# A change to a kernel

A Trainium2 kernel in Tile for eight cores. Each change is traced through the code before it is run; then its result is given, and at the end why.

## The inputs

From the reference program:

~~~python
D_MODEL = 2048
BATCH = 1
SEQ = 256
DEPTH = 1
CTX_LEN = 256
GRID_W = 64
D_CONV = D_MODEL // 2
CONV_WIDTH = 31
CONV_PAD = (CONV_WIDTH - 1) // 2
D_HGRN = D_MODEL // 2
HGRN_HEAD_DIM = 128
HGRN_HEADS = D_HGRN // HGRN_HEAD_DIM
HGRN_CHUNK = 64
D_FF = 4 * D_MODEL
N_MOD = 6
EPS = 1e-6
D_IN = 5 * D_HGRN + 2 * D_CONV + 2 * D_MODEL
kernel_name = 'hybrid_conformer_hgrn2_diffusion_block'
_drawn_inputs = setup_float32
def setup_float32(seed: int = 0) -> dict:
    key = jax.random.key(0)
    ks = jax.random.split(key, 24)
    f32 = jnp.float32
    def nrm(k, shape, scale):
        return jax.random.normal(k, shape, f32) * scale
    def gain(k, shape):
        return 1.0 + 0.05 * jax.random.normal(k, shape, f32)
    return {
        'x': nrm(ks[0], (BATCH, SEQ, D_MODEL), 1.0),
        'c': nrm(ks[1], (BATCH, D_MODEL), 1.0),
        'ctx': nrm(ks[2], (BATCH, CTX_LEN, D_MODEL), 1.0),
        'c_ctx': nrm(ks[3], (D_MODEL,), 1.0),
        'w_mod': nrm(ks[4], (DEPTH, D_MODEL, N_MOD * D_MODEL), 0.5 * D_MODEL ** -0.5),
        'b_mod': nrm(ks[5], (DEPTH, N_MOD * D_MODEL), 0.02),
        'norm_pre_mix': gain(ks[6], (DEPTH, D_MODEL)),
        'norm_post_mix': gain(ks[7], (DEPTH, D_MODEL)),
        'norm_pre_mlp': gain(ks[8], (DEPTH, D_MODEL)),
        'norm_post_mlp': gain(ks[9], (DEPTH, D_MODEL)),
        'w_in': nrm(ks[10], (DEPTH, D_MODEL, D_IN), D_MODEL ** -0.5),
        'conv_dw_w': nrm(ks[11], (DEPTH, CONV_WIDTH, D_CONV), CONV_WIDTH ** -0.5),
        'conv_dw_b': nrm(ks[12], (DEPTH, D_CONV), 0.02),
        'conv_ln_g': gain(ks[13], (DEPTH, D_CONV)),
        'conv_ln_b': nrm(ks[14], (DEPTH, D_CONV), 0.02),
        'conv_pw_w': nrm(ks[15], (DEPTH, D_CONV, D_MODEL), D_CONV ** -0.5),
        'hgrn_lb_logits': nrm(ks[16], (2, DEPTH + 1, D_HGRN), 0.5),
        'hgrn_norm_g': gain(ks[17], (DEPTH, D_HGRN)),
        'hgrn_out_w': nrm(ks[18], (DEPTH, D_HGRN, D_MODEL), D_HGRN ** -0.5),
        'w_out': nrm(ks[19], (DEPTH, D_MODEL, D_MODEL), D_MODEL ** -0.5),
        'mlp_w1': nrm(ks[20], (DEPTH, D_MODEL, D_FF), D_MODEL ** -0.5),
        'mlp_w2': nrm(ks[21], (DEPTH, D_FF, D_MODEL), D_FF ** -0.5),
    }
def setup_float32(seed=0):
    import zlib
    import numpy as np
    out = dict(_drawn_inputs(seed))
    spreads = {}
    factors = {'ctx': 5.557,
     'c_ctx': 6.981,
     'norm_pre_mix': 3.022,
     'norm_post_mix': 3.584,
     'norm_pre_mlp': 3.554,
     'norm_post_mlp': 3.82,
     'conv_dw_b': 20.792,
     'conv_ln_g': 23.655,
     'conv_ln_b': 61.48,
     'hgrn_lb_logits': 6.371,
     'hgrn_norm_g': 5.442}
    for name, (base, spread) in spreads.items():
        noise = np.random.default_rng([zlib.crc32(name.encode()), seed]).standard_normal(out[name].shape)
        drawn = base * np.exp(spread * noise) if base else spread * noise
        out[name] = __import__('jax').numpy.asarray(drawn.astype(out[name].dtype))
    for name, factor in factors.items():
        out[name] = (out[name] * factor).astype(out[name].dtype)
    return out
def setup_inputs():
    return {k: jnp.asarray(v).astype(jnp.bfloat16) for k, v in setup_float32(0).items()}
~~~

## The kernel

This version passes the check below. Parts that the changes do not touch are left out, as marked.

~~~python
import ml_dtypes
import numpy as np
from concourse import bass, mybir
BF = mybir.dt.bfloat16
F32 = mybir.dt.float32
U16 = mybir.dt.uint16
ALU = mybir.AluOpType
AF = mybir.ActivationFunctionType
ET = mybir.EngineType
GROUPS = [list(range(8))]
EPS = 1e-6
LEVELS = (1, 2, 4, 8, 16, 32, 64)
def input_shard_spec():
    return {}
def _constants():
    p = np.arange(128)
    ident = np.eye(128)
    stacked = (p[:, None] % 64 == np.arange(64)[None, :]).astype(float)
    masks = [ident]
    for b in LEVELS:
        masks.append(((p[:, None] // (2 * b) == p[None, :] // (2 * b)) & (p[:, None] // b != p[None, :] // b)).astype(float))
    sel = np.zeros((128, 2, 32))
    for h in range(2):
        sel[p, h, h * 16 + p % 16] = 1.0
    same = (p[:, None] % 16 == p[None, :] % 16).astype(float)
    cat = lambda parts: np.concatenate(parts, 1).astype(ml_dtypes.bfloat16)
    return cat([ident, stacked]), cat(masks), cat([sel.reshape(128, 64), same])
def kernel(tc, ins, outs):
    nc = tc.nc
    with tc.manual_schedule(engines={ET.PE, ET.Activation, ET.DVE, ET.SP}):
        _body(tc, nc, ins, outs[0])
def _body(tc, nc, ins, out):
    v, s, g, pe, sp = nc.vector, nc.scalar, nc.gpsimd, nc.tensor, nc.sync
    tabs = [nc.inline_tensor(t, name=f"tab{n}") for n, t in enumerate(_constants())]
    x, ctx = ins["x"], ins["ctx"]
    w_mod, w_in = ins["w_mod"], ins["w_in"]
    with (
        tc.sbuf_pool(name="w", bufs=1) as wp,
        tc.sbuf_pool(name="a", bufs=1) as ap,
        tc.psum_pool(name="ps", bufs=6) as pp,
    ):
        def ps(name, shape=(128, 512), dt=F32, tag="p"):
            return pp.tile(list(shape), dt, name=name, tag=tag, **({} if tag == "p" else {"bufs": 1}))
        KB = 1024
        place = {}
        def region(start, *names):
            at = start
            for nm, size in names:
                place[nm] = at
                at += size
        region(0, ("Tf", 2 * KB), ("Tr", 2 * KB), *[(f"T{z}{2 << n}", max(32, 1024 >> n)) for n in range(7) for z in "fr"],
               ("sg_ff0", KB), ("sg_fb0", KB), ("sg_ff1", KB), ("sg_fb1", KB),
               ("fc0", KB), ("fc1", KB), ("ec0", KB), ("ec1", KB), ("kc0", KB), ("kc1", KB),
               *[(f"XY{n}", KB) for n in range(10)])
        region(64 * KB, ("fa0", 4 * KB), ("fa1", 4 * KB))
        region(72 * KB, ("t1", 2 * KB), ("t2", 2 * KB))
        region(40 * KB, ("ym0", 4 * KB), ("ym1", 4 * KB))
        region(76 * KB, ("ys0", 4 * KB), ("ys1", 4 * KB), ("at0", 2 * KB), ("at1", 2 * KB))
        region(108 * KB, ("sqj", 4 * KB), ("sqd", 4 * KB))
        region(124 * KB, ("ht", 16 * KB))
        region(124 * KB, ("vec", 4 * KB), ("wide0", 3 * KB), ("x10", KB), ("x11", KB), ("h20", KB), ("h21", KB), ("yg0", KB),
               ("yg1", KB), ("wide3", KB), ("rl", 2 * KB))
        def sb(name, shape, dt=F32, **kw):
            if name in place:
                return wp.tile(list(shape), dt, name=name, offset=place[name])
            return ap.tile(list(shape), dt, name=name, **kw)
        def gather(dst, src, stream):
            with tc.collective(replica_groups=GROUPS, shared_outs=[dst[:]], sems=1, stream=stream) as cc:
                inc = cc.remote_dma_broadcast_einops(dst[:], src, remote_sem=cc.sems[0], repeat="R p f -> S p R f")
                cc.wait_inc(cc.sems[0], inc, acquire=[dst[:]])
        ra = sb("ra", [32, 128], BF)
        s.dma_start(out=ra[0:16, :], in_=ins["c"][0, :].rearrange("(a b) -> a b", b=128))
        s.dma_start(out=ra[16:32, :], in_=ins["c_ctx"][:].rearrange("(a b) -> a b", b=128))
        ct0 = sb("ct0", [128, 192], BF)
        s.dma_start(out=ct0[:], in_=tabs[0][:, :])
# ... lines 76 to 78 left out
        sel, same = ct[:, 0:64].rearrange("p (j t) -> p j t", j=2), ct[:, 64:192]
        xr = wp.tile([128, 4, 2048], BF, name="xr", offset=0)
        wm1 = wp.tile([128, 16, 512], BF, name="wm1", offset=16 * KB)
        wi = {}
        off = 32 * KB
        for nm, wdt in (("ff", 128), ("fb", 128), ("q", 128), ("i", 128), ("cg", 128), ("cv", 128), ("g", 128),
                        ("gc", 256), ("gh", 256)):
            wi[nm] = wp.tile([128, 16, wdt], BF, name="wi_" + nm, offset=off)
            off += 16 * wdt * 2
        wm2 = wp.tile([128, 16, 768], BF, name="wm2", offset=76 * KB)
        wm3 = wp.tile([128, 16, 256], BF, name="wm3", offset=100 * KB)
        wpw = wp.tile([128, 8, 256], BF, name="wpw", offset=108 * KB)
        wo = wp.tile([128, 8, 256], BF, name="wo", offset=112 * KB)
        wout = wp.tile([128, 2, 2048], BF, name="wout", offset=116 * KB)
        sync = mybir.DependencyInfo(mybir.DependencyClass.Sync, mybir.DependencyReason.DATA)
        chain = []
        def load(out_, in_, after=None, lag=None):
            d = sp.dma_start(out=out_, in_=in_).ins
            if after is not None:
                tc.add_manual_dep(d, after.name, sync)
            if lag is not None:
                tc.add_manual_dep(d, chain[-lag].name, sync)
            chain.append(d)
        def load_k(out_, in_, parts, between=0, **kw):
            step = out_.shape[1] // parts
            for n in range(parts):
                load(out_[:, n * step:(n + 1) * step, :], in_[:, n * step:(n + 1) * step, :], **kw)
                if between:
                    fill(between)
        for t in range(2):
            load(xr[:, t, :], x[0, t * 128:t * 128 + 128, :])
        pid = sp.partition_id()
        def wmod_cols(chunk):
            return w_mod[0, :, bass.ds(pid * 256 + chunk * 2048, 256)].rearrange("(k p) n -> p k n", p=128)
        offs = {"i": 0, "ff": 1024, "fb": 2048, "q": 3072, "g": 4096}
        def load_wi(nm, parts=2, **kw):
            t = wi[nm]
            if nm in offs:
                load_k(t, w_in[0, :, bass.ds(pid * 128 + offs[nm], 128)].rearrange("(k p) n -> p k n", p=128), parts, **kw)
            elif nm in ("cv", "cg"):
                base = 5120 if nm == "cv" else 6144
                for h in range(2):
                    load(t[:, :, h * 64:(h + 1) * 64],
                         w_in[0, :, bass.ds(pid * 64 + base + h * 512, 64)].rearrange("(k p) n -> p k n", p=128),
                         lag=kw["lag"])
            else:
                base = 7168 if nm == "gc" else 9216
                load_k(t, w_in[0, :, bass.ds(pid * 256 + base, 256)].rearrange("(k p) n -> p k n", p=128), parts, **kw)
# ... lines 127 to 129 left out
        def load_mod_rows(dst, h):
            sp.dma_start(out=dst, in_=rowed(ins["b_mod"][0, bass.ds(pid * 256 + h * 2048, 256)]))
        def load_gain_rows(dst, nm):
            sp.dma_start(out=dst, in_=rowed(ins[nm][0, bass.ds(pid * 256, 256)]))
# ... lines 134 to 136 left out
        for h in range(2):
            for kh in range(2):
                load(wm1[:, kh * 8:kh * 8 + 8, h * 256:(h + 1) * 256], wmod_cols(h)[:, kh * 8:kh * 8 + 8, :])
        rb = sb("rb", [28, 128], BF)
        v.memset(rb[:], 0.0)
        cw = ins["conv_dw_w"]
        hh, hv = bass.ds(pid * 64, 64), bass.ds(pid * 64 + 512, 64)
        small = [lambda: sp.dma_start(out=rb[23:27, :],
                                      in_=ins["hgrn_lb_logits"][:, :, bass.ds(pid * 128, 128)].rearrange("a b n -> (a b) n")),
                 lambda: sp.dma_start(out=rb[0:16, 0:64], in_=cw[0, 0:31:2, hh]),
                 lambda: sp.dma_start(out=rb[0:15, 64:128], in_=cw[0, 1:31:2, hh]),
                 lambda: sp.dma_start(out=rb[16:20, 64:128], in_=cw[0, 12:19:2, hv]),
                 lambda: sp.dma_start(out=rb[16:19, 0:64], in_=cw[0, 13:18:2, hv])]
        for n, nm in enumerate(("conv_dw_b", "conv_ln_g", "conv_ln_b")):
            small.append(lambda n=n, nm=nm: sp.dma_start(out=rb[20 + n:21 + n, 0:64], in_=ins[nm][0:1, hh]))
            small.append(lambda n=n, nm=nm: sp.dma_start(out=rb[20 + n:21 + n, 64:128], in_=ins[nm][0:1, hv]))
        small.append(lambda: sp.dma_start(out=rb[27:28, :], in_=ins["hgrn_norm_g"][0:1, bass.ds(pid * 128, 128)]))
        for h in range(4):
            small.append(lambda h=h: load_mod_rows(rbn[2 + 2 * h:4 + 2 * h, :], 2 + h))
        for n, nm in enumerate(("norm_post_mix", "norm_pre_mlp", "norm_post_mlp")):
            small.append(lambda n=n, nm=nm: load_gain_rows(rbn[10 + 2 * n:12 + 2 * n, :], nm))
        def fill(n):
            for _ in range(min(n, len(small))):
                small.pop(0)()
        gcw = w_in[0, :, bass.ds(pid * 256 + 7168, 256)].rearrange("(k p) n -> p k n", p=128)
        for n in range(4):
            load(wi["gc"][:, n * 4:n * 4 + 4, :], gcw[:, n * 4:n * 4 + 4, :], lag=4)
            fill(2)
        mhalf = sb("mhalf", [128, 2])
        v.memset(mhalf[:], -0.5)
        epst = sb("epst", [128, 1])
        v.memset(epst[:], EPS)
        g8 = sb("g8", [128, 4, 2])
        v.memset(g8[:], 1.0)
        warm = sb("warm", [128, 1])
        s.activation(warm[:], epst[:], AF.Sigmoid)
        rst = sb("rst", [128, 4])
        ssq = sb("ssq", [128, 2, 4])
        dg = sb("dg", [128, 4, 128], BF)
        junk = sb("junk", [128, 256], BF)
        sqj = sb("sqj", [128, 1024], BF)
        sqd = sb("sqd", [128, 1024], BF)
        def square_sum(t):
            v.scalar_tensor_tensor(sqd[:], xr[:, t, 0:1024], 1.0, xr[:, t, 0:1024], ALU.mult, ALU.mult,
                                   accum_out=ssq[:, 0, t:t + 1])
            s.activation(sqj[:], xr[:, t, 1024:2048], AF.Square, accum_out=ssq[:, 1, t:t + 1])
        def token_scale(w):
            sl = slice(2 * w, 2 * w + 2)
            v.tensor_tensor(rst[:, sl], ssq[:, 0, sl], ssq[:, 1, sl], ALU.add)
            v.tensor_scalar(rst[:, sl], rst[:, sl], 1.0 / 2048, EPS, ALU.mult, ALU.add)
            last = g.tensor_tensor(rst[:, sl], rst[:, sl], mhalf[:, 0:2], ALU.pow)
            for t in (2 * w, 2 * w + 1):
                v.tensor_scalar(dg[:, t, :], ident, rst[:, t:t + 1], None, ALU.mult)
            return last.ins
        square_sum(0)
        pc = ps("pc", (128, 32), BF)
        pe.transpose(pc[:], ra[:], ident[0:32, 0:32])
        sgc_ = sb("sgc_", [128, 32])
# ... lines 195 to 204 left out
        v.tensor_copy(cm1[:], prm[:])
        pm = ps("pm", (128, 2, 2, 2))
        def mod1(h):
            for b in range(2):
                for k in range(16):
                    pe.matmul(pm[:, h, b, :], lhsT=wm1[:, k, h * 256 + b * 128:h * 256 + b * 128 + 128], rhs=sct[:, k, :],
                              start=k == 0, stop=k == 15)
# ... lines 212 to 214 left out
        def transpose_pair(w, kp, tag="p"):
            px = ps("px", tag=tag)
            for kk in range(2):
                k = kp * 2 + kk
                for t in range(2):
                    pe.matmul(px[:, kk * 256 + t * 128:kk * 256 + (t + 1) * 128],
                              lhsT=xr[:, w * 2 + t, k * 128:(k + 1) * 128], rhs=dg[:, w * 2 + t, :], start=True, stop=True)
            return px
        xp = [transpose_pair(0, kp, "p" if kp < 5 else ("Zf", "Zr")[kp - 5]) for kp in range(4)]
        mod1(1)
        m1s = sb("m1s", [128, 2, 2, 2])
        v.tensor_tensor(m1s[:].rearrange("p h b w -> p (h b) w"), pm[:].rearrange("p h b w -> p (h b) w"),
                        cm1[:, 0:4].unsqueeze(2).to_broadcast([128, 4, 2]), ALU.add)
        v.scalar_tensor_tensor(m1s[:, 1], m1s[:, 1], 1.0, cm1[:, 4:6].unsqueeze(2).to_broadcast([128, 2, 2]),
                                          ALU.add, ALU.mult)
        mcol = sb("mcol", [128, 8, 8])
        xp += [transpose_pair(0, kp, "p" if kp < 5 else ("Zf", "Zr")[kp - 5]) for kp in range(4, 7)]
        gather(mcol, m1s[:].rearrange("p h b w -> p (h b w)"), "m1")
        mc = mcol[:].rearrange("p r (h b w) -> p r h b w", h=2, b=2)
        for t in (2, 3):
            load(xr[:, t, :], ctx[0, t % 2 * 128:t % 2 * 128 + 128, :], lag=3)
            fill(2)
        load_wi("q", lag=3, between=2)
        load_wi("ff", lag=3, between=2)
        load_wi("fb", lag=3, between=2)
        load(mk[:].rearrange("p a b -> p (a b)"), tabs[1][:, :])
        for nm in ("cg", "cv", "i", "g", "gh"):
            load_wi(nm, lag=3, between=2)
        for h in range(2):
            load(wpw[h * 64:(h + 1) * 64],
                 ins["conv_pw_w"][0, h * 512:(h + 1) * 512, bass.ds(pid * 256, 256)].rearrange("(k p) n -> p k n", p=64), lag=3)
        load(wo[:], ins["hgrn_out_w"][0, :, bass.ds(pid * 256, 256)].rearrange("(k p) n -> p k n", p=128), lag=3)
        for h in range(3):
            load_k(wm2[:, :, h * 256:(h + 1) * 256], wmod_cols(2 + h), 4, lag=4)
        load(ct[:], tabs[2][:, :])
        load_k(wout, ins["w_out"][0, bass.ds(pid * 256, 256), :].rearrange("(k p) n -> p k n", p=128), 2, lag=3)
        xo = sb("xo", [128, 2, 256], BF)
        for ch in range(8):
            sp.dma_start(out=xo[ch * 16:(ch + 1) * 16, :, :],
                         in_=x[0].rearrange("(j t) f -> t j f", j=2)[bass.ds(pid * 16, 16), :, ch * 256:(ch + 1) * 256])
        ht = sb("ht", [128, 16, 512], BF)
        def modulate_pair(px, w, kp):
            for kk in range(2):
                k = kp * 2 + kk
                sl = ht[:, k, w * 256:(w + 1) * 256]
                src_, sc_, sh_ = px[:, kk * 256:(kk + 1) * 256], mc[:, kp, 1, kk, w:w + 1], mc[:, kp, 0, kk, w:w + 1]
                if k % 2:
                    s.activation(sl, src_, AF.Identity, scale=sc_, bias=sh_)
                else:
                    v.tensor_scalar(sl, src_, sc_, sh_, ALU.mult, ALU.add)
        xp.append(transpose_pair(0, 7))
        for kp in range(8):
            modulate_pair(xp[kp], 0, kp)
# ... lines 268 to 272 left out
        with tc.issue_after(x_scaled):
# ... lines 274 to 276 left out
            g.memset(uv[:], 0.0)
        class Proj:
            def __init__(self, nm, w=0, blk=0):
                self.t, self.k, self.nm, self.w, self.blk = ps("p_" + nm), 0, nm, w, blk
            def go(self, n=16):
                for k in range(self.k, self.k + n):
                    rhs = ht[:, k, self.w * 256:(self.w + 1) * 256]
                    pe.matmul(self.t[:, 0:256], lhsT=wi[self.nm][:, k, self.blk * 128:(self.blk + 1) * 128], rhs=rhs,
                              start=k == 0, stop=k == 15)
                self.k += n
                return self.t[:, 0:256]
        gate = {nm: sb("gate_" + nm, [128, 2, 256], BF) for nm in ("gc", "gh")}
        def gates(nm, pieces):
            both = [Proj(nm, blk=b) for b in range(2)]
            for _ in range(pieces):
                for b in range(2):
                    both[b].go(16 // pieces)
            for b in range(2):
                s.activation(gate[nm][:, b, :], both[b].t[:, 0:256], AF.Sigmoid)
        gates("gc", 8)
        square_sum(2)
        square_sum(3)
        token_scale(1)
        for kp in range(8):
            modulate_pair(transpose_pair(1, kp), 1, kp)
        pr = ps("pr", (128, 28), BF)
        pe.transpose(pr[:], rb[:], ident[0:28, 0:28])
        cols = sb("cols", [128, 28])
        v.tensor_copy(cols[:], pr[:])
        lbd = sb("lbd", [128, 2])
        lb = sb("lb", [128, 2])
        olb = sb("olb", [128, 2])
        lv = cols[:, 23:27].rearrange("p (a b) -> p a b", b=2)
        v.tensor_tensor(lbd[:], lv[:, :, 0], lv[:, :, 1], ALU.subtract)
        s.activation(lb[:], lbd[:], AF.Sigmoid)
        v.tensor_scalar(olb[:], lb[:], -1.0, 1.0, ALU.mult, ALU.add)
        g.tensor_tensor(dgc[:], stacked.unsqueeze(1).to_broadcast([128, 20, 64]),
                        cols[:, 0:20].unsqueeze(2).to_broadcast([128, 20, 64]), ALU.mult)
        pq = Proj("q").go()
        sq = sb("sq", [128, 256])
        s.activation(sq[:], pq, AF.Sigmoid)
        q = sb("q", [128, 256])
        v.scalar_tensor_tensor(q[:], pq, 128.0 ** -0.5, sq[:], ALU.mult, ALU.mult)
        kst = sb("kst", [128, 2, 256], BF)
        def context_keys(d, pf):
            nm = ("ff", "fb")[d]
            sg = sb(f"sg_{nm}1", [128, 256])
            s.activation(sg[:], pf, AF.Sigmoid)
            fc = sb(f"fc{d}", [128, 256])
            ec = sb(f"ec{d}", [128, 256])
            kc = sb(f"kc{d}", [128, 256])
            src = sg[:][:, rev] if d == 0 else sg[:]
            g.tensor_scalar(fc[:], src, olb[:, d:d + 1], lb[:, d:d + 1], ALU.mult, ALU.add)
            g.tensor_scalar(kc[:], fc[:], -1.0, 1.0, ALU.mult, ALU.add)
            def finish():
                v.memset(ec[:, 0:1], 1.0)
                v.tensor_tensor_scan(ec[:, 1:256], fc[:, 0:255], zer[:, 0:255], 1.0, ALU.mult, ALU.add)
                o_ = kst[:, d, :][:, rev] if d == 0 else kst[:, d, :]
                v.scalar_tensor_tensor(o_, kc[:], 1.0, ec[:], ALU.mult, ALU.mult)
            return finish
# ... lines 337 to 361 left out
        XY = [sb(f"XY{n}", [128, 2, 256], BF) for n in range(10)]
        sto = sb("sto", [128, 2, 128], BF)
        def level(li):
            B = (LEVELS + (128,))[li]
            n = 256 // (2 * B)
            xy = XY[1 + li]
            zin = Zf[:].rearrange("p c (n h b) -> p (c n) h b", h=2, b=B)[:, :, 1, :]
            s.copy(xy[:].rearrange("p c (n h b) -> p (c n) h b", h=2, b=B)[:, :, 1, :], zin)
            tt = Ts[li][0][:].rearrange("p c (n h) -> p (c n) h", h=2)[:, :, 0:1].to_broadcast([128, 2 * n, B])
            v.tensor_tensor(zin, zin, tt, ALU.mult)
            for c in range(2):
                zin = Zr[:, c, :][:, rev].rearrange("p (n h b) -> p n h b", h=2, b=B)[:, :, 0, :]
                s.copy(xy[:, c, :].rearrange("p (n h b) -> p n h b", h=2, b=B)[:, :, 0, :], zin)
            zin = Zr[:].rearrange("p c (n h b) -> p (c n) h b", h=2, b=B)[:, :, 1, :]
            tt = Ts[li][1][:].rearrange("p c (n h) -> p (c n) h", h=2)[:, :, 0:1].to_broadcast([128, 2 * n, B])
            v.tensor_tensor(zin, zin, tt, ALU.mult)
        def scores(n):
            t = ps("sc", (128, 2, 128))
            for sj in range(2):
                tj = 1 - sj if n == 8 else sj
                pe.matmul(t[:, sj, :], lhsT=XY[n][:, 1, sj * 128:(sj + 1) * 128], rhs=XY[n][:, 0, tj * 128:(tj + 1) * 128],
                          start=True, stop=True)
            if n == 8:
                v.tensor_copy(sto[:], t[:])
            else:
                m = mk[:, n, :].bitcast(U16).unsqueeze(1).to_broadcast([128, 2, 128])
                v.copy_predicated(std[:], m, t[:])
        def conv_inputs(cvs, scg):
            for lo in range(2):
                g.tensor_tensor(uh[lo * 64:lo * 64 + 64, :, 15 - lo:79 - lo], cvs[0:64].rearrange("p (r c) -> p r c", c=64),
                                scg[0:64, :].rearrange("p (r c) -> p r c", c=64), ALU.mult)
            for lo in range(2):
                g.tensor_tensor(uv[64 - lo * 64:128 - lo * 64, 3 - lo:7 - lo, :],
                                cvs[64:128].rearrange("p (r c) -> p r c", c=64),
                                scg[64:128, :].rearrange("p (r c) -> p r c", c=64), ALU.mult)
        kk_ = sb("kk_", [128, 256])
        def diagonal():
            g.tensor_tensor(kk_[:], Tf[:, 0, :], Tf[:, 1, :], ALU.add)
            g.tensor_scalar(XY[0][:, 1, :], kk_[:], -1.0, 2.0, ALU.mult, ALU.add)
            g.tensor_copy(XY[0][:, 0, :], q[:])
        vt = sb("vt", [128, 4, 128], BF)
        class Values:
            def __init__(self, h):
                self.h, self.t = h, ps("pv", (128, 2, 128))
            def go(self, t):
                for k in range(16):
                    pe.matmul(self.t[:, t, :], lhsT=ht[:, k, (self.h * 2 + t) * 128:(self.h * 2 + t + 1) * 128],
                              rhs=wi["i"][:, k, :], start=k == 0, stop=k == 15)
            def out(self):
                s.copy(vt[:, self.h * 2:self.h * 2 + 2, :], self.t[:])
        level(0)
        pfbc = Proj("fb", w=1).go()
        pcg_ = Proj("cg")
        pcg_.go(8)
        scores(1)
        finish_b = context_keys(1, pfbc)
        level(1)
        pcg = pcg_.go(8)
        scores(2)
        level(2)
        scg = sb("scg", [128, 256])
        s.activation(scg[:], pcg, AF.Sigmoid)
        pcv_ = Proj("cv")
        pcv_.go(8)
        scores(3)
        level(3)
        pcv = pcv_.go(8)
        cvs = sb("cvs", [128, 256])
        s.copy(cvs[:], pcv)
        conv_inputs(cvs, scg)
        scores(4)
        level(4)
        va = Values(0)
        va.go(0)
        scores(5)
        level(5)
        va.go(1)
        va.out()
        scores(6)
        pch, pcw = ps("pch"), ps("pcw")
        for k in range(8):
            pe.matmul(pch[0:64, 0:256], lhsT=dgc[:, k, :], rhs=uh[:, :, 2 * k:2 * k + 64], start=k == 0, stop=False)
        level(6)
        scores(7)
        for k in range(8, 16):
            pe.matmul(pch[0:64, 0:256], lhsT=dgc[:, k, :], rhs=uh[:, :, 2 * k:2 * k + 64], start=False, stop=k == 15)
        for k in range(4):
            pe.matmul(pcw[64:128, 0:256], lhsT=dgc[:, 16 + k, :], rhs=uv[:, 2 * k:2 * k + 4, :], start=k == 0, stop=k == 3)
        us = sb("us", [128, 256], BF)
        level(7)
        s.activation(us[64:128], pcw[64:128, 0:256], AF.Identity, bias=cols[64:128, 20:21])
        v.tensor_scalar(us[0:64], pch[0:64, 0:256], cols[0:64, 20:21], None, ALU.add)
        s.copy(XY[9][:, 0, :], Zf[:, 0, :])
        s.copy(XY[9][:, 1, :], Zr[:, 0, :][:, rev])
        scores(8)
        vb = Values(1)
        vb.go(0)
        put = ps("put", (128, 2, 128), BF, tag="Zf")
        bst = sb("bst", [128, 2, 6])
        for tj in range(2):
            pe.transpose(put[:, tj, :], us[:, tj * 128:(tj + 1) * 128], ident)
            v.bn_stats(bst[:, tj, :], put[:, tj, :])
        bsa = sb("bsa", [128, 8, 12])
        gather(bsa, bst[:].rearrange("p a b -> p (a b)"), "u")
        finish_b()
        diagonal()
        vb.go(1)
        vb.out()
        scores(0)
        pk = ps("pk", (128, 2, 2, 128), BF)
        for d in range(2):
            for t in range(2):
                pe.transpose(pk[:, d, t, :], kst[:, d, t * 128:(t + 1) * 128], ident)
        kt_ = sb("kt_", [128, 2, 2, 128], BF)
        s.copy(kt_[:], pk[:])
        pg_ = Proj("g")
        pg_.go(4)
        pst = ps("pst", (128, 2, 128))
        for d in range(2):
            for t in range(2):
                pe.matmul(pst[:, d, :], lhsT=kt_[:, d, t, :], rhs=vt[:, 2 + t, :], start=t == 0, stop=t == 1)
        st0 = sb("st0", [128, 2, 128], BF)
        s.copy(st0[:], pst[:])
        pg_.go(4)
        po = ps("po", (128, 2, 128), tag="Zr")
        for tj in range(2):
            tsl = slice(tj * 128, tj * 128 + 128)
            pe.matmul(po[:, tj, :], lhsT=XY[9][:, 0, tsl], rhs=st0[:, 0, :], start=True, stop=False)
            pe.matmul(po[:, tj, :], lhsT=XY[9][:, 1, tsl], rhs=st0[:, 1, :], start=False, stop=False)
            pe.matmul(po[:, tj, :], lhsT=std[:, tj, :], rhs=vt[:, tj, :], start=False, stop=False)
            pe.matmul(po[:, tj, :], lhsT=sto[:, 1 - tj, :], rhs=vt[:, 1 - tj, :], start=False, stop=True)
        pg = pg_.go(8)
        oss = sb("oss", [128, 2])
        ors = sb("ors", [128, 2])
        on = sb("on", [128, 2, 128], BF)
        for tj in range(2):
            s.activation(junk[:, 0:128], po[:, tj, :], AF.Square, accum_out=oss[:, tj:tj + 1])
        mv = sb("mv", [128, 2, 2])
        lrs = sb("lrs", [128, 2])
        un = sb("un", [128, 2, 128], BF)
        bsc = sb("bsc", [128, 2, 8, 6])
        v.tensor_copy(bsc[:].rearrange("p t r f -> p r t f"), bsa[:].rearrange("p r (t f) -> p r t f", t=2))
        for tj in range(2):
            v.bn_aggr(mv[:, tj, :], bsc[:, tj].rearrange("p r f -> p (r f)"))
        v.tensor_scalar(lrs[:], mv[:, :, 1], EPS, None, ALU.add)
        g.tensor_tensor(lrs[:], lrs[:], mhalf[:, 0:2], ALU.pow)
        sgg = sb("sgg", [128, 256])
        s.activation(sgg[:], pg, AF.Sigmoid)
        gg = sb("gg", [128, 256])
        pun = ps("pun", (128, 256), BF)
        pot = ps("pot", (128, 256), BF)
        for tj in range(2):
            v.tensor_scalar(un[:, tj, :], put[:, tj, :], mv[:, tj, 0:1], lrs[:, tj:tj + 1], ALU.subtract, ALU.mult)
        v.tensor_scalar(ors[:], oss[:], 1.0 / 128, EPS, ALU.mult, ALU.add)
        g.tensor_tensor(ors[:], ors[:], mhalf[:, 0:2], ALU.pow)
        both = [Proj("gh", blk=b) for b in range(2)]
        both[0].go(4)
        for tj in range(2):
            pe.transpose(pun[:, tj * 128:(tj + 1) * 128], un[:, tj, :], ident)
        both[0].go(12)
        zsg = sb("zsg", [128, 256])
        zl = sb("zl", [128, 256])
        zs = sb("zs", [128, 256], BF)
        s.activation(zsg[:], pun[:], AF.Sigmoid, scale=cols[:, 21:22], bias=cols[:, 22:23])
        v.tensor_scalar(zl[:], pun[:], cols[:, 21:22], cols[:, 22:23], ALU.mult, ALU.add)
        v.scalar_tensor_tensor(zs[:], zl[:], 1.0, zsg[:], ALU.mult, ALU.mult)
        za = sb("za", [128, 8, 256], BF)
        gather(za, zs[:], "z")
        for tj in range(2):
            v.tensor_scalar(on[:, tj, :], po[:, tj, :], ors[:, tj:tj + 1], None, ALU.mult)
        for tj in range(2):
            pe.transpose(pot[:, tj * 128:(tj + 1) * 128], on[:, tj, :], ident)
        v.scalar_tensor_tensor(gg[:], pg, cols[:, 27:28], sgg[:], ALU.mult, ALU.mult)
        os_ = sb("os_", [128, 256], BF)
        v.tensor_tensor(os_[:], pot[:], gg[:], ALU.mult)
        oa = sb("oa", [128, 8, 256], BF)
        gather(oa, os_[:], "o")
        both[1].go(16)
        for b in range(2):
            s.activation(gate["gh"][:, b, :], both[b].t[:, 0:256], AF.Sigmoid)
        s.activation(warm[:], gate["gh"][:, 1, 255:256], AF.Sqrt)
        w1 = wp.tile([128, 16, 1024], BF, name="w1", offset=0)
        for fg in range(2):
            load_k(w1[:, :, fg * 512:(fg + 1) * 512],
                   ins["mlp_w1"][0, :, bass.ds(pid * 1024 + fg * 512, 512)].rearrange("(k p) n -> p k n", p=128), 8, lag=4)
        load_k(wm3, wmod_cols(5), 4, lag=4)
        prn = ps("prn", (128, 16), BF)
        pe.transpose(prn[:], rbn[:], ident[0:16, 0:16])
        cm = sb("cm", [128, 16])
        v.tensor_copy(cm[:], prn[:])
        v.tensor_copy(g8[:, 0, :], cm[:, 10:12])
        v.tensor_copy(g8[:, 2:4, :], cm[:, 12:16].rearrange("p (a b) -> p a b", b=2))
        m2c = sb("m2c", [128, 4, 2])
        vec = sb("vec", [128, 4, 256])
        def mod2_columns(w, c0, n):
            t = ps("pm2", (128, 2 * n))
            for f in range(2 * n):
                for k in range(16):
                    pe.matmul(t[:, f:f + 1], lhsT=w[:, k, f * 128:(f + 1) * 128], rhs=sct[:, k, 0:1], start=k == 0, stop=k == 15)
            mine = m2c[:, c0:c0 + n, :]
            v.tensor_tensor(mine.rearrange("p a b -> p (a b)"), t[:], cm[:, 2 + 2 * c0:2 + 2 * (c0 + n)], ALU.add)
            if c0 <= 2 < c0 + n:
                v.tensor_scalar(m2c[:, 2, :], m2c[:, 2, :], 1.0, None, ALU.add)
            v.tensor_tensor(mine, mine, g8[:, c0:c0 + n, :], ALU.mult)
            every = sb(f"m2a{c0}", [128, 8, 2 * n])
            gather(every, mine.rearrange("p a b -> p (a b)"), f"m2{c0}")
            return every
        def mod2_rows(every, c0, n):
            wide = sb(f"wide{c0}", [128, 2 * n, 8, 16])
            g.tensor_copy(wide[:], every[:].rearrange("p r a -> p a r").unsqueeze(3).to_broadcast([128, 2 * n, 8, 16]))
            for a in range(n):
                t = ps("pvec", (128, 256))
                for b in range(2):
                    pe.matmul(t[:, b * 128:(b + 1) * 128], lhsT=wide[:, 2 * a + b].rearrange("p r q -> p (r q)"), rhs=identf[:],
                              start=True, stop=True)
                s.copy(vec[:, c0 + a, :], t[:])
        m2a = mod2_columns(wm2, 0, 3)
        t1 = sb("t1", [128, 2, 2, 128])
        t2 = sb("t2", [128, 2, 2, 128])
        mt = sb("mt", [128, 2, 256], BF)
        samef = sb("samef", [128, 128])
        v.tensor_copy(samef[:], same)
        def outproj(w, src, nm, j, dst):
            js = slice(j * 128, j * 128 + 128)
            t = ps("yo", (128, 2, 128))
            for b in range(2):
                for r in range(8):
                    pe.matmul(t[:, b, :], lhsT=w[:, r, b * 128:(b + 1) * 128], rhs=src[:, r, js], start=r == 0, stop=r == 7)
            v.tensor_tensor(dst[:, j], t[:], gate[nm][:, :, js], ALU.mult)
        def merged(j):
            outproj(wo, oa, "gh", j, t2)
            v.scalar_tensor_tensor(mt[:, :, j * 128:j * 128 + 128], t2[:, j], 1.0, t1[:, j], ALU.mult, ALU.add)
        def block(lhs, w, kn, n, ys):
            t = ps("py")
            for k in range(kn):
                pe.matmul(t[:], lhsT=lhs(k), rhs=w[:, k, n * 512:(n + 1) * 512], start=k == 0, stop=k == kn - 1)
            if n % 2:
                s.copy(ys[:, n * 512:(n + 1) * 512], t[:])
            else:
                v.tensor_copy(ys[:, n * 512:(n + 1) * 512], t[:])
        def scatter(j, ys, name):
            yr = sb(f"yr{j}", [128, 2048], BF)
            with tc.collective(replica_groups=GROUPS, shared_outs=[yr[:]], sems=1, stream=f"{name}{j}") as cc:
                inc = cc.remote_dma_broadcast_einops(yr[:], ys[:], remote_sem=cc.sems[0],
                                                     rearrange="R (S q) f -> S (R q) f", sizes=dict(S=8, R=8))
                cc.wait_inc(cc.sems[0], inc, acquire=[yr[:]])
            return yr
        def reduce(yr):
            t = ps("pred", (128, 256))
            for c in range(4):
                for h in range(2):
                    pe.matmul(t[c * 32:(c + 1) * 32, :], lhsT=sel[:, h, :], rhs=yr[:, (2 * c + h) * 256:(2 * c + h + 1) * 256],
                              start=h == 0, stop=h == 1, tile_position=(0, c * 32))
            return t
        def row_rstd(ss, name):
            t = ps("pss", (128, 1))
            pe.matmul(t[:], lhsT=samef[:], rhs=ss[:], start=True, stop=True)
            r = sb("r" + name, [128, 1])
            s.activation(r[:], t[:], AF.Sqrt, scale=1.0 / 2048, bias=epst[:])
            v.reciprocal(r[:], r[:])
            return r
        def warm_pe(n, src):
            t = ps("pw")
            for k in range(n):
                pe.matmul(t[:], lhsT=ident, rhs=src, start=True, stop=True)
        class Mid:
            def __init__(self, j, yr):
                self.j, self.yr = j, yr
            def a(self):
                j = self.j
                t = reduce(self.yr)
                self.ss = sb(f"ssa{j}", [128, 1])
                s.activation(junk[:], t[:], AF.Square, accum_out=self.ss[:])
                self.yg = sb(f"yg{j}", [128, 256])
                v.tensor_tensor(self.yg[:], t[:], vec[:, 0, :], ALU.mult)
            def b(self):
                j = self.j
                r = row_rstd(self.ss, f"a{j}")
                self.x1 = sb(f"x1{j}", [128, 256])
                v.scalar_tensor_tensor(self.x1[:], self.yg[:], r[:], xo[:, j, :], ALU.mult, ALU.add)
                self.ss = sb(f"ssb{j}", [128, 1])
                s.activation(junk[:], self.x1[:], AF.Square, accum_out=self.ss[:])
                self.h2 = sb(f"h2{j}", [128, 256])
                v.scalar_tensor_tensor(self.h2[:], self.x1[:], 1.0, vec[:, 2, :], ALU.mult, ALU.mult)
            def c(self):
                j = self.j
                r = row_rstd(self.ss, f"b{j}")
                self.h2b = sb(f"h2b{j}", [128, 256], BF)
                v.scalar_tensor_tensor(self.h2b[:], self.h2[:], r[:], vec[:, 1, :], ALU.mult, ALU.add)
            def d(self):
                j = self.j
                ph = ps("ph", (128, 2, 128), BF)
                for b in range(2):
                    pe.transpose(ph[:, b, :], self.h2b[:, b * 128:(b + 1) * 128], ident)
                hs_ = sb(f"hs{j}", [128, 256], BF)
                if j:
                    s.copy(hs_[:], ph[:].rearrange("p a b -> p (a b)"))
                else:
                    v.tensor_copy(hs_[:], ph[:].rearrange("p a b -> p (a b)"))
                self.ha = sb(f"ha{j}", [128, 8, 256], BF)
                gather(self.ha, hs_[:], f"h{j}")
        ysend = [sb(f"ym{j}", [128, 2048], BF) for j in range(2)]
        yrecv = []
        for j in range(2):
            if j == 0:
                outproj(wpw, za, "gc", 0, t1)
            merged(j)
            if j == 0:
                outproj(wpw, za, "gc", 1, t1)
            for n in range(4):
                block(lambda k: mt[:, k, j * 128:(j + 1) * 128], wout, 2, n, ysend[j])
            yrecv.append(scatter(j, ysend[j], "y"))
            if j == 0:
                mod2_rows(m2a, 0, 3)
        m0, m1 = Mid(0, yrecv[0]), Mid(1, yrecv[1])
        m0.a()
        m0.b()
        m0.c()
        m0.d()
        m1.a()
        m1.b()
        m1.c()
        w2 = wp.tile([128, 8, 2048], BF, name="w2", offset=32 * KB)
        for n in range(4):
            load_k(w2[:, :, n * 512:(n + 1) * 512],
                   ins["mlp_w2"][0, bass.ds(pid * 1024, 1024), n * 512:(n + 1) * 512].rearrange("(k p) n -> p k n", p=128), 4,
                   lag=4)
        at = [sb(f"at{j}", [128, 8, 128], BF) for j in range(2)]
        def mlp1(m, fg):
            t = ps("pa", (128, 4, 128))
            hv_ = m.ha[:].rearrange("p s (b ch q) -> p b ch s q", b=2, ch=8)
            for f in range(4):
                for k in range(16):
                    pe.matmul(t[:, f, :], lhsT=w1[:, k, (fg * 4 + f) * 128:(fg * 4 + f + 1) * 128], rhs=hv_[:, k % 2, k // 2],
                              start=k == 0, stop=k == 15)
            rl = sb("rl", [128, 4, 128])
            s.activation(rl[:], t[:], AF.Relu)
            v.scalar_tensor_tensor(at[m.j][:, fg * 4:fg * 4 + 4, :], t[:], 0.0, rl[:], ALU.max, ALU.mult)
        m1.d()
        mlp1(m0, 0)
        mlp1(m0, 1)
        m3a = mod2_columns(wm3, 3, 1)
        mlp1(m1, 0)
        mod2_rows(m3a, 3, 1)
        mlp1(m1, 1)
        class Tail:
            def __init__(self, m, yr):
                self.m, self.yr = m, yr
            def a(self):
                j = self.m.j
                t = reduce(self.yr)
                self.ss = sb(f"ssc{j}", [128, 1])
                s.activation(junk[:], t[:], AF.Square, accum_out=self.ss[:])
                self.yg = sb(f"y2g{j}", [128, 256])
                v.tensor_tensor(self.yg[:], t[:], vec[:, 3, :], ALU.mult)
            def b(self):
                j = self.m.j
                r = row_rstd(self.ss, f"c{j}")
                x2 = sb(f"x2{j}", [128, 256], BF)
                v.scalar_tensor_tensor(x2[:], self.yg[:], r[:], self.m.x1[:], ALU.mult, ALU.add)
                self.fa = sb(f"fa{j}", [128, 8, 256], BF)
                with tc.collective(replica_groups=GROUPS, shared_outs=[self.fa[:]], sems=1, stream=f"f{j}") as cc:
                    inc = cc.remote_dma_broadcast_einops(self.fa[:], x2[:], remote_sem=cc.sems[0],
                                                         repeat="R (c q) f -> S (R q) c f", sizes=dict(c=8))
                    cc.wait_inc(cc.sems[0], inc, acquire=[self.fa[:]])
            def c(self):
                j = self.m.j
                sp.dma_start(out=out[0, j * 128:(j + 1) * 128, :], in_=self.fa[:].rearrange("p c f -> p (c f)"))
        y2 = [sb(f"ys{j}", [128, 2048], BF) for j in range(2)]
        for n in range(4):
            block(lambda k: at[0][:, k, :], w2, 8, n, y2[0])
        t0 = Tail(m0, scatter(0, y2[0], "z"))
        block(lambda k: at[1][:, k, :], w2, 8, 0, y2[1])
        block(lambda k: at[1][:, k, :], w2, 8, 1, y2[1])
        t0.a()
        block(lambda k: at[1][:, k, :], w2, 8, 2, y2[1])
# ... lines 738 to 745 left out
~~~

## The check

Each version is built for the chip and then run in the instruction-level simulator with its race detector on. The run must end, and the outputs must be finite and agree with the reference within bounds. A version can fail by a data race, a semaphore race, a deadlock, NaN or inf, wrong values, a read of memory that it has not written, or a refusal by the build. The simulator fills memory that was never written with NaN and refuses most reads of bytes that still belong to an earlier tile. Tile gives a tile its slot at its first write; tiles of one tag take their slots in the order in which the code first writes them, while other ready work may be reordered; a deadlock over slots is found when the kernel is built. The race detector takes semaphore waits and drains, with what follows from them, as order. Queue order serves between TensorE's matmuls and transposes, except in the row-tile case below; on another engine it does not order a compute instruction's write after an earlier compute instruction's read, whatever the distance. It also counts as data races, when nothing orders them, two engines on one PSUM bank and 32-partition quadrant, reads included; two matmuls from different row tiles of one tiling mode into one bank and quadrant; and two Pool instructions in which different Q7 cores both read or both write the same 16 partitions, the cores being counted from each operand's start partition. A wait on an engine's compute instruction covers its earlier compute instructions. Most reads of SBUF or PSUM bytes last written under another tensor's name are refused, padding included.

## Change 1, to the kernel above

~~~diff
--- before.py
+++ after.py
@@ -53,13 +53,14 @@
                ("fc0", KB), ("fc1", KB), ("ec0", KB), ("ec1", KB), ("kc0", KB), ("kc1", KB),
                *[(f"XY{n}", KB) for n in range(10)])
         region(64 * KB, ("fa0", 4 * KB), ("fa1", 4 * KB))
-        region(72 * KB, ("t1", 2 * KB), ("t2", 2 * KB))
+        region(60 * KB, ("t1", 2 * KB), ("t2", 2 * KB))
         region(40 * KB, ("ym0", 4 * KB), ("ym1", 4 * KB))
-        region(76 * KB, ("ys0", 4 * KB), ("ys1", 4 * KB), ("at0", 2 * KB), ("at1", 2 * KB))
+        region(76 * KB, ("ys0", 4 * KB), ("ys1", 4 * KB), ("at0", 2 * KB), ("at1", 2 * KB),
+               ("vec", 4 * KB), ("x10", KB), ("x11", KB), ("h20", KB), ("h21", KB), ("yg0", KB), ("yg1", KB), ("wide3", KB))
+        region(108 * KB, ("rl", 2 * KB))
+        region(48 * KB, ("wide0", 3 * KB))
         region(108 * KB, ("sqj", 4 * KB), ("sqd", 4 * KB))
         region(124 * KB, ("ht", 16 * KB))
-        region(124 * KB, ("vec", 4 * KB), ("wide0", 3 * KB), ("x10", KB), ("x11", KB), ("h20", KB), ("h21", KB), ("yg0", KB),
-               ("yg1", KB), ("wide3", KB), ("rl", 2 * KB))
         def sb(name, shape, dt=F32, **kw):
             if name in place:
                 return wp.tile(list(shape), dt, name=name, offset=place[name])
@@ -160,7 +161,7 @@
                 small.pop(0)()
         gcw = w_in[0, :, bass.ds(pid * 256 + 7168, 256)].rearrange("(k p) n -> p k n", p=128)
         for n in range(4):
-            load(wi["gc"][:, n * 4:n * 4 + 4, :], gcw[:, n * 4:n * 4 + 4, :], lag=4)
+            load(wi["gc"][:, n * 4:n * 4 + 4, :], gcw[:, n * 4:n * 4 + 4, :], lag=5)
             fill(2)
         mhalf = sb("mhalf", [128, 2])
         v.memset(mhalf[:], -0.5)
@@ -232,7 +233,7 @@
         gather(mcol, m1s[:].rearrange("p h b w -> p (h b w)"), "m1")
         mc = mcol[:].rearrange("p r (h b w) -> p r h b w", h=2, b=2)
         for t in (2, 3):
-            load(xr[:, t, :], ctx[0, t % 2 * 128:t % 2 * 128 + 128, :], lag=3)
+            load(xr[:, t, :], ctx[0, t % 2 * 128:t % 2 * 128 + 128, :], lag=5)
             fill(2)
         load_wi("q", lag=3, between=2)
         load_wi("ff", lag=3, between=2)
@@ -247,7 +248,6 @@
         for h in range(3):
             load_k(wm2[:, :, h * 256:(h + 1) * 256], wmod_cols(2 + h), 4, lag=4)
         load(ct[:], tabs[2][:, :])
-        load_k(wout, ins["w_out"][0, bass.ds(pid * 256, 256), :].rearrange("(k p) n -> p k n", p=128), 2, lag=3)
         xo = sb("xo", [128, 2, 256], BF)
         for ch in range(8):
             sp.dma_start(out=xo[ch * 16:(ch + 1) * 16, :, :],
@@ -293,10 +293,10 @@
                     both[b].go(16 // pieces)
             for b in range(2):
                 s.activation(gate[nm][:, b, :], both[b].t[:, 0:256], AF.Sigmoid)
-        gates("gc", 8)
         square_sum(2)
         square_sum(3)
         token_scale(1)
+        gates("gc", 8)
         for kp in range(8):
             modulate_pair(transpose_pair(1, kp), 1, kp)
         pr = ps("pr", (128, 28), BF)
@@ -410,11 +410,9 @@
             def out(self):
                 s.copy(vt[:, self.h * 2:self.h * 2 + 2, :], self.t[:])
         level(0)
-        pfbc = Proj("fb", w=1).go()
         pcg_ = Proj("cg")
         pcg_.go(8)
         scores(1)
-        finish_b = context_keys(1, pfbc)
         level(1)
         pcg = pcg_.go(8)
         scores(2)
@@ -431,12 +429,12 @@
         conv_inputs(cvs, scg)
         scores(4)
         level(4)
-        va = Values(0)
-        va.go(0)
+        pfbc_ = Proj("fb", w=1)
+        pfbc_.go(8)
         scores(5)
         level(5)
-        va.go(1)
-        va.out()
+        pfbc = pfbc_.go(8)
+        finish_b = context_keys(1, pfbc)
         scores(6)
         pch, pcw = ps("pch"), ps("pcw")
         for k in range(8):
@@ -454,17 +452,22 @@
         s.copy(XY[9][:, 0, :], Zf[:, 0, :])
         s.copy(XY[9][:, 1, :], Zr[:, 0, :][:, rev])
         scores(8)
-        vb = Values(1)
-        vb.go(0)
+        va = Values(0)
+        va.go(0)
         put = ps("put", (128, 2, 128), BF, tag="Zf")
         bst = sb("bst", [128, 2, 6])
         for tj in range(2):
             pe.transpose(put[:, tj, :], us[:, tj * 128:(tj + 1) * 128], ident)
+        for tj in range(2):
             v.bn_stats(bst[:, tj, :], put[:, tj, :])
         bsa = sb("bsa", [128, 8, 12])
         gather(bsa, bst[:].rearrange("p a b -> p (a b)"), "u")
         finish_b()
         diagonal()
+        va.go(1)
+        va.out()
+        vb = Values(1)
+        vb.go(0)
         vb.go(1)
         vb.out()
         scores(0)
@@ -490,12 +493,6 @@
             pe.matmul(po[:, tj, :], lhsT=XY[9][:, 1, tsl], rhs=st0[:, 1, :], start=False, stop=False)
             pe.matmul(po[:, tj, :], lhsT=std[:, tj, :], rhs=vt[:, tj, :], start=False, stop=False)
             pe.matmul(po[:, tj, :], lhsT=sto[:, 1 - tj, :], rhs=vt[:, 1 - tj, :], start=False, stop=True)
-        pg = pg_.go(8)
-        oss = sb("oss", [128, 2])
-        ors = sb("ors", [128, 2])
-        on = sb("on", [128, 2, 128], BF)
-        for tj in range(2):
-            s.activation(junk[:, 0:128], po[:, tj, :], AF.Square, accum_out=oss[:, tj:tj + 1])
         mv = sb("mv", [128, 2, 2])
         lrs = sb("lrs", [128, 2])
         un = sb("un", [128, 2, 128], BF)
@@ -505,41 +502,51 @@
             v.bn_aggr(mv[:, tj, :], bsc[:, tj].rearrange("p r f -> p (r f)"))
         v.tensor_scalar(lrs[:], mv[:, :, 1], EPS, None, ALU.add)
         g.tensor_tensor(lrs[:], lrs[:], mhalf[:, 0:2], ALU.pow)
-        sgg = sb("sgg", [128, 256])
-        s.activation(sgg[:], pg, AF.Sigmoid)
-        gg = sb("gg", [128, 256])
         pun = ps("pun", (128, 256), BF)
-        pot = ps("pot", (128, 256), BF)
         for tj in range(2):
             v.tensor_scalar(un[:, tj, :], put[:, tj, :], mv[:, tj, 0:1], lrs[:, tj:tj + 1], ALU.subtract, ALU.mult)
-        v.tensor_scalar(ors[:], oss[:], 1.0 / 128, EPS, ALU.mult, ALU.add)
-        g.tensor_tensor(ors[:], ors[:], mhalf[:, 0:2], ALU.pow)
-        both = [Proj("gh", blk=b) for b in range(2)]
-        both[0].go(4)
         for tj in range(2):
             pe.transpose(pun[:, tj * 128:(tj + 1) * 128], un[:, tj, :], ident)
-        both[0].go(12)
         zsg = sb("zsg", [128, 256])
         zl = sb("zl", [128, 256])
         zs = sb("zs", [128, 256], BF)
         s.activation(zsg[:], pun[:], AF.Sigmoid, scale=cols[:, 21:22], bias=cols[:, 22:23])
+        oss = sb("oss", [128, 2])
+        ors = sb("ors", [128, 2])
+        on = sb("on", [128, 2, 128], BF)
+        for tj in range(2):
+            s.activation(junk[:, 0:128], po[:, tj, :], AF.Square, accum_out=oss[:, tj:tj + 1])
         v.tensor_scalar(zl[:], pun[:], cols[:, 21:22], cols[:, 22:23], ALU.mult, ALU.add)
         v.scalar_tensor_tensor(zs[:], zl[:], 1.0, zsg[:], ALU.mult, ALU.mult)
         za = sb("za", [128, 8, 256], BF)
         gather(za, zs[:], "z")
+        v.tensor_scalar(ors[:], oss[:], 1.0 / 128, EPS, ALU.mult, ALU.add)
+        g.tensor_tensor(ors[:], ors[:], mhalf[:, 0:2], ALU.pow)
+        pg = pg_.go(8)
+        sgg = sb("sgg", [128, 256])
+        s.activation(sgg[:], pg, AF.Sigmoid)
+        gg = sb("gg", [128, 256])
+        v.scalar_tensor_tensor(gg[:], pg, cols[:, 27:28], sgg[:], ALU.mult, ALU.mult)
+        def gh_block(t, j, b):
+            for k in range(16):
+                pe.matmul(t[:, b, :], lhsT=wi["gh"][:, k, b * 128:(b + 1) * 128], rhs=ht[:, k, j * 128:(j + 1) * 128],
+                          start=k == 0, stop=k == 15)
+        def gh_out(t, j):
+            s.activation(gate["gh"][:, :, j * 128:(j + 1) * 128], t[:], AF.Sigmoid)
+        pgh = ps("pgh", (128, 2, 128))
+        gh_block(pgh, 0, 0)
+        pot = ps("pot", (128, 256), BF)
         for tj in range(2):
             v.tensor_scalar(on[:, tj, :], po[:, tj, :], ors[:, tj:tj + 1], None, ALU.mult)
         for tj in range(2):
             pe.transpose(pot[:, tj * 128:(tj + 1) * 128], on[:, tj, :], ident)
-        v.scalar_tensor_tensor(gg[:], pg, cols[:, 27:28], sgg[:], ALU.mult, ALU.mult)
         os_ = sb("os_", [128, 256], BF)
-        v.tensor_tensor(os_[:], pot[:], gg[:], ALU.mult)
+        o_sent = v.tensor_tensor(os_[:], pot[:], gg[:], ALU.mult).ins
         oa = sb("oa", [128, 8, 256], BF)
         gather(oa, os_[:], "o")
-        both[1].go(16)
-        for b in range(2):
-            s.activation(gate["gh"][:, b, :], both[b].t[:, 0:256], AF.Sigmoid)
-        s.activation(warm[:], gate["gh"][:, 1, 255:256], AF.Sqrt)
+        gh_block(pgh, 0, 1)
+        gh_out(pgh, 0)
+        load_k(wout, ins["w_out"][0, bass.ds(pid * 256, 256), :].rearrange("(k p) n -> p k n", p=128), 2, after=o_sent)
         w1 = wp.tile([128, 16, 1024], BF, name="w1", offset=0)
         for fg in range(2):
             load_k(w1[:, :, fg * 512:(fg + 1) * 512],
@@ -661,22 +668,25 @@
                 self.ha = sb(f"ha{j}", [128, 8, 256], BF)
                 gather(self.ha, hs_[:], f"h{j}")
         ysend = [sb(f"ym{j}", [128, 2048], BF) for j in range(2)]
-        yrecv = []
-        for j in range(2):
-            if j == 0:
-                outproj(wpw, za, "gc", 0, t1)
-            merged(j)
-            if j == 0:
-                outproj(wpw, za, "gc", 1, t1)
-            for n in range(4):
-                block(lambda k: mt[:, k, j * 128:(j + 1) * 128], wout, 2, n, ysend[j])
-            yrecv.append(scatter(j, ysend[j], "y"))
-            if j == 0:
-                mod2_rows(m2a, 0, 3)
-        m0, m1 = Mid(0, yrecv[0]), Mid(1, yrecv[1])
+        out_blocks = lambda j, ns: [block(lambda k: mt[:, k, j * 128:(j + 1) * 128], wout, 2, n, ysend[j]) for n in ns]
+        outproj(wpw, za, "gc", 0, t1)
+        merged(0)
+        outproj(wpw, za, "gc", 1, t1)
+        out_blocks(0, range(4))
+        m0 = Mid(0, scatter(0, ysend[0], "y"))
+        pgh = ps("pgh", (128, 2, 128))
+        for b in range(2):
+            gh_block(pgh, 1, b)
+        gh_out(pgh, 1)
+        s.activation(warm[:], gate["gh"][:, 1, 255:256], AF.Sqrt)
+        mod2_rows(m2a, 0, 3)
         m0.a()
+        merged(1)
         m0.b()
+        out_blocks(1, range(2))
         m0.c()
+        out_blocks(1, range(2, 4))
+        m1 = Mid(1, scatter(1, ysend[1], "y"))
         m0.d()
         m1.a()
         m1.b()
@@ -687,23 +697,24 @@
                    ins["mlp_w2"][0, bass.ds(pid * 1024, 1024), n * 512:(n + 1) * 512].rearrange("(k p) n -> p k n", p=128), 4,
                    lag=4)
         at = [sb(f"at{j}", [128, 8, 128], BF) for j in range(2)]
-        def mlp1(m, fg):
+        def mlp1(m, fg, between=None):
             t = ps("pa", (128, 4, 128))
             hv_ = m.ha[:].rearrange("p s (b ch q) -> p b ch s q", b=2, ch=8)
             for f in range(4):
                 for k in range(16):
                     pe.matmul(t[:, f, :], lhsT=w1[:, k, (fg * 4 + f) * 128:(fg * 4 + f + 1) * 128], rhs=hv_[:, k % 2, k // 2],
                               start=k == 0, stop=k == 15)
+                if f == 0 and between is not None:
+                    between()
             rl = sb("rl", [128, 4, 128])
             s.activation(rl[:], t[:], AF.Relu)
             v.scalar_tensor_tensor(at[m.j][:, fg * 4:fg * 4 + 4, :], t[:], 0.0, rl[:], ALU.max, ALU.mult)
-        m1.d()
-        mlp1(m0, 0)
+        mlp1(m0, 0, m1.d)
         mlp1(m0, 1)
         m3a = mod2_columns(wm3, 3, 1)
         mlp1(m1, 0)
+        mlp1(m1, 1)
         mod2_rows(m3a, 3, 1)
-        mlp1(m1, 1)
         class Tail:
             def __init__(self, m, yr):
                 self.m, self.yr = m, yr
~~~

### Trace

1. The diff in order.
 - Regions: `t1`, `t2` go from 72 KiB to 60 KiB. `vec`, `x10`..`yg1` and `wide3` go from 124 KiB to after `at1`. `rl` goes to 108 KiB and `wide0` to 48 KiB.
 - `wi["gc"]` loads take `lag=5`, and so do the two ctx loads.
 - The early `wout` load is removed.
 - `gates("gc", 8)` moves behind `token_scale(1)`.
 - `pfbc`/`context_keys(1)` move from level 0 to level 5. `Values(0)` moves behind `scores(8)`, with `vb` after it.
 - `put` transposes and `bn_stats` become two loops.
 - `ors`, `pg`, `gg`, `pot` move behind the z gather. `gh` becomes `pgh` per token half. `wout` loads after `o_sent`.
 - Out-projection: `gh` half 1, `mod2_rows`, `Mid(0)` and the second half are interleaved.
 - `mlp1` takes a callback for `m1.d`; `mod2_rows(m3a...)` moves behind `mlp1(m1, 1)`.

2. Addresses, per partition. `wi` starts at 32 KiB: ff 32, fb 36, q 40, i 44, cg 48, cv 52, g 56, gc 60 to 68, gh 68 to 76. `wm2` is 16·768·2 = 24 KiB at 76 to 100, `wm3` 100 to 108, `wpw` 108, `wo` 112, `wout` 116 to 124, `ht` 124 to 140. Later `w1` takes 0 to 32 and `w2` takes 32 to 64. The new chain from 76: ys0 76, ys1 80, at0 84, at1 86, vec 88 to 92, x10 92, x11 93, h20 94, h21 95, yg0 96, yg1 97, wide3 98 to 99. All of it lies inside `wm2`. The top of the pool stays 140 KiB, so space does not grow.

3. Does any relocated tile overwrite a live one? `vec` is first written in `mod2_rows(m2a, 0, 3)`, after `mod2_columns(wm2, 0, 3)`, the last reader of `wm2`. `t1`, `t2` (62 to 64 for `t2`) lie in `wi["gc"]`, read last by `gates("gc", 8)`. `wide0` is 6·8·16·4 = 3072 bytes at 48 to 51, over `wi["cg"]`, whose last reader is `pcg = pcg_.go(8)`. `rl` is 2 KiB over `wpw`, read last by `outproj(wpw, za, "gc", 1, t1)`, long before `mlp1`. No live tile is hit.

4. Does `w2` (32 to 64 KiB) start too early over `ym0`, `ym1`, `wide0`, `t1`, `t2`? Its loads stand after `m1.c()`. By then `merged(1)` has read `t1` and `t2`, `wide0` has fed its matmuls, and `scatter(1, ysend[1], "y")` has been issued. Tile makes the first `w2` write wait for those releases, and none of them depends on a later SP load. `x1` at 92 and 93 outlives `ys0` and `ys1`, but the ranges are disjoint, which the Tail's read of `self.m.x1` needs.

5. Why `vec` left 124 KiB matters: `gh_block(pgh, 1, b)` reads `ht[:, k, 128:256]` late. Nothing placed now lies in 124 to 140 apart from `ht`, so its data survives to that read. `wi["gh"]` at 68 to 76 survives too: `t1`/`t2` no longer lie at 72, and `fa0`, `fa1` at 64 to 72 come in the Tail.

6. Lags. Before the first gc load the chain holds two `xr` loads and four `wm1` loads among the printed ones, at least six, so `chain[-5]` exists. Later lags pick older loads. With the two `wout` entries gone from the early place, the first `w1` load's `lag=4` picks the third entry from the newest early one and the two `wout` ones: `ct` is at -3, the last `wm2` load at -4. All targets are earlier on SP, so no cycle arises.

7. Can the `after=o_sent` wait hang SP? `o_sent` is the DVE `tensor_tensor` that writes `os_`. It needs `pot`, `gg`, and through them `po`, `ors`, `pg`. The weights behind these, g and i among them, are loaded on SP before this point, and the `wout` reads come later in `block`. The bytes 116 to 124 have no other tile; `sqd` is 2 KiB at 112. The wait is met.

8. `gates` after `square_sum(3)`: ACT now does the two squares, which need ctx rows, then the gate sigmoids. The ctx loads have no wait on ACT or PE. PE order is still gc matmuls and then `transpose_pair(1, kp)`. On `sqj` and `sqd`, the later users `wpw` and `wo` wait for `square_sum(3)`, which now comes sooner. There is no ring.

9. Level loop. `pfbc_` is one bank, written k 0 to 7, then `scores(5)` in another bank, then k 8 to 15. Its bank's only `start` is at k=0, so the sum is not broken. `finish_b` is defined by `context_keys(1, pfbc)` before its call after the u gather; `kst[:, 1]` is written there before the `pk` transposes. `va.go(0)`, `va.go(1)`, `va.out()` fill `vt[:, 0:2]` and `vb` fills `vt[:, 2:4]`, before `pst` and `po` read them. In `pv` the second `start` clears only bits, not the first half's data, as the Trainium skill's PSUM page states.

10. Slots of tag `p`, six. Around the new output code: `pg_` from before `pst`, then `pun`, `pgh`, `pot`. `pk` and `pst` release through `s.copy`, `pun` through its sigmoid and `zl`. At most four are long-lived. In the out-projection: `pgh` (second), one `pvec`, `pred`, `yo`, one or two `py`, each freed by ACT or DVE work that needs no later PE write. In `mlp1`, `pa` is open while `ph` takes one. Is there a cycle through `pred`? It is released by `v.tensor_tensor(self.yg[:], t[:], vec[:, 0, :]...)`, and `vec` is written by `s.copy` from `pvec` matmuls earlier on PE. None.

11. PSUM conflicts. `po` is read by ACT squares and then by DVE `on`; these are accesses of one tile, which Tile serializes by bank. `put` likewise: both transposes, then both `bn_stats`. `pgh`: PE writes half b=0, other banks, half b=1, then `gh_out` reads both. One group is complete before the next `start`, so the cleared bits cost nothing.

12. `gate["gh"]` coverage. `gh_out(pgh, 0)` writes columns 0:128, read by `merged(0)`. `gh_out(pgh, 1)` writes 128:256 before `warm` reads column 255 and before `merged(1)`. The products are the same: `ht[:, k, j*128:...]` against `wi["gh"]` block b lands in `t[:, b]`, matching `gate[:, b, js]`.

13. Reordered sums: `ors` is computed after `oss` and its pow before `on`; `sgg` before `gg` before `os_`. `t1[:, 1]` is written before `merged(1)`. `mt` columns 128:256 are written by `merged(1)`, behind the blocks that read 0:128. `out_blocks` binds its own `j`. `vec[:, 3]` is written by the moved `mod2_rows(m3a, 3, 1)` ahead of `Tail.a`.

14. Collectives. The order in code is y0, y1, h0, h1, m23, as peers also issue it. `m0.a()` blocks PE on y0 on every core, and y0 is sent without anything from `merged(1)`. So y1 follows once y0 lands. For data, Pool's wide copies wait only on m2 gathers, issued earlier. Does `ors`'s pow behind the z gather on Pool close a loop? The z send needs `zs`, which needs neither `ors` nor `on`, so it does not.

15. `m1.d` inside `mlp1(m0, 0)`: runs after f=0, reads `h2b1` written by `m1.c()`. Its transposes go to `ph`, another bank.

16. Left out are lines 738 to 745, which end the Tail and may call `warm_pe`; their sources are unseen. They get `m1`, `y2` and `t0` as before. The riskiest new access is `gh_block(pgh, 1, b)` reading `ht` late; it is closed by moving `vec` and its neighbours out of 124 KiB into dead bytes. No fault was found, so the forecast is a pass.

Verdict before the run: it passes the check (chance of passing: 88 in 100).

### Result

The version passed the check.

## Why change 1 passed

A near version deadlocked:

~~~text
concourse.bass_interp.DeadlockException: Deadlock detected!
Tile yr0_1794 (needed by I-1796, InstRemoteDMABroadcastHostgenTriggerAnt from kernel.py::611) is waiting for a slot of tag 'yr0' (without tag= or offset=, a tile's tag is its name) of pool 'a' (bufs=1); all of that tag's slots are held by yr0_1234.
Tile t1_1156 (needed by I-1180, InstTensorTensor from kernel.py::597) is waiting for a slot of tag 'offset=73728 bytes=2048 bufs=1 align_bytes=32' of pool 'w' (bufs=1); live tiles on the bytes of that tag's free slots: wi_gh_122.
[cut]
~~~

From that version to this one:

~~~diff
--- before.py
+++ after.py
@@ -54,5 +54,5 @@
                *[(f"XY{n}", KB) for n in range(10)])
         region(64 * KB, ("fa0", 4 * KB), ("fa1", 4 * KB))
-        region(72 * KB, ("t1", 2 * KB), ("t2", 2 * KB))
+        region(60 * KB, ("t1", 2 * KB), ("t2", 2 * KB))
         region(40 * KB, ("ym0", 4 * KB), ("ym1", 4 * KB))
         region(76 * KB, ("ys0", 4 * KB), ("ys1", 4 * KB), ("at0", 2 * KB), ("at1", 2 * KB),
~~~

The easiest place to break was the address of `t1` and `t2`. In this change `wi["gh"]` stays live past the first out-projection: `gh_block(pgh, 1, b)` reads it after `outproj(wpw, za, "gc", 0, t1)`, `merged(0)` and the first scatter. Nine weight tiles from 32 KiB put `wi_gc` at 60 to 68 KiB and `wi_gh` at 68 to 76.

The near version kept `region(72 * KB, ("t1", 2 * KB), ("t2", 2 * KB))`. Its `t1` then lies at 73728 bytes, inside `wi_gh`. The message says so: `t1_1156` waits for a slot and the live tile on those bytes is `wi_gh_122`. `t1` is written by the DVE `tensor_tensor` of `outproj`, yet `wi_gh` is freed only after the matmuls of `gh_block(pgh, 1, b)`, which stand on PE behind `out_blocks(0, range(4))`, whose operand `mt` is computed from `t1`. That is a cycle. The `yr0` line is likely a consequence or a second member of the stall; the message is cut.

`region(60 * KB, ...)` puts both tiles on `wi_gc`, whose last reader is `gates("gc", 8)`, long before. The rule, that a tile placed at an offset waits for live tiles on its bytes, comes from the message. In the kernel before the change 72 KiB was safe because both `Proj("gh", blk=b)` ended before the out-projection.

On a chip. No chip run of this version is shown, and a pass in the simulator leaves that open.

The trace in hindsight. The forecast was right. Step 3 closed the `t1`/`t2` placement on `gates("gc", 8)`, and step 5 named the late `wi["gh"]` read and that `t1`/`t2` "no longer lie at 72", though it did not say that 72 would deadlock.

The addresses in step 3 hold: `t1` is at 60 to 62 and `t2` at 62 to 64, both inside `wi["gc"]` at 60 to 68.

Step 6 is misworded in "picks the third entry", but its positions hold: the early printed loads end in the last `wm2` load and `ct`, the two moved `wout` loads follow, and so the first `w1` load's `chain[-4]` is the last `wm2` load and `chain[-3]` is `ct`.

Step 16 rests on left-out lines. The result settles the slot, lag and `after=o_sent` doubts.

To carry over. When a change moves a tile's last reader later, as with `wi["gh"]` here, list every tile placed at an offset on its bytes, and check, for each one first written after that tile's own first write, that the reader does not wait for its first write, through data or through an engine's queue.
